# A change to a kernel

A Trainium2 kernel in Tile. Each change is traced through the code before it is run; then its result is given, and at the end why.

## The inputs

From the reference program:

~~~python
D_MODEL = 1024
BATCH = 1
SEQ = 512
DEPTH = 1
GRID_W = 64
CTX_LEN = 256
N_HEADS = 8
HEAD_DIM = 128
D_GDN = N_HEADS * HEAD_DIM
CONV_K = 5
GDN_CHUNK = 64
SGU_GROUPS = 8
SGU_GROUP_DIM = 128
D_SGU = SGU_GROUPS * SGU_GROUP_DIM
SGU_CHUNK = 128
ROWS_PER_CHUNK = SGU_CHUNK // GRID_W
N_EXPERT_GROUPS = 4
EXPERTS_PER_GROUP = 8
N_EXPERTS = N_EXPERT_GROUPS * EXPERTS_PER_GROUP
TOP_K = 2
D_EXPERT = 256
N_MOD = 6
EPS = 1e-6
COL_BETA = 3 * D_GDN
COL_A = COL_BETA + 2 * N_HEADS
COL_Z = COL_A + 2 * N_HEADS
COL_U = COL_Z + D_GDN
COL_V = COL_U + D_SGU
COL_GATE = COL_V + D_SGU
D_IN = COL_GATE + 2 * D_MODEL
kernel_name = 'hybrid_gdn_sgu_hmoe_dit_block'
~~~

The reference program's inputs, by name, type and shape:

~~~text
x: float32 [1, 512, 1024]
c: float32 [1, 1024]
ctx: float32 [1, 256, 1024]
c_ctx: float32 [1024]
ada_w: float32 [1, 1024, 6144]
ada_b: float32 [1, 6144]
norm_mix_g: float32 [1, 1024]
w_in: float32 [1, 1024, 8224]
conv_w: float32 [1, 5, 3072]
a_log: float32 [1, 2, 8]
dt_bias: float32 [1, 2, 8]
gdn_norm_g: float32 [1, 128]
sgu_ln_g: float32 [1, 1024]
sgu_ln_b: float32 [1, 1024]
sgu_w: float32 [1, 8, 128, 128]
sgu_b: float32 [1, 8, 128]
w_branch_a: float32 [1, 1024, 1024]
w_branch_b: float32 [1, 1024, 1024]
w_out: float32 [1, 1024, 1024]
norm_ffn_g: float32 [1, 1024]
router_group_w: float32 [1, 1024, 4]
router_group_b: float32 [1, 4]
router_expert_w: float32 [1, 1024, 32]
router_expert_b: float32 [1, 32]
expert_w1: float32 [1, 32, 1024, 256]
expert_w3: float32 [1, 32, 1024, 256]
expert_w2: float32 [1, 32, 256, 1024]
final_norm_g: float32 [1024]
~~~

## The kernel

This version passes the check below. Parts that the changes do not touch are left out, as marked.

~~~python
from contextlib import ExitStack
import numpy as np
import concourse.bass as bass
import concourse.tile as tile
from concourse import bass_utils, mybir
from concourse import bacc as _bacc
from concourse._compat import with_exitstack
F32 = mybir.dt.float32
F32R = mybir.dt.float32r
I32 = mybir.dt.int32
U32 = mybir.dt.uint32
AF = mybir.ActivationFunctionType
ALU = mybir.AluOpType
PSUM = bass.MemoryType.PSUM
DRAM = bass.MemoryType.DRAM
MUL, ADD, SUB = ALU.mult, ALU.add, ALU.subtract
D = 1024
KT = 8
T = 512
# ... lines 20 to 22 left out
NCC, NLC = 2, 4
NCH = NCC + NLC
NM, NML = 2 * NCH, 2 * NLC
CAP = 128
NS, NB, NW = 5, 15, 5
NR = 32 - NS
# ... lines 29 to 34 stand in the diff
    shape = list(ap.shape)
    idx = [slice(None)] * len(shape)
    idx.insert(axis, None)
    shape.insert(axis, n)
    return ap[tuple(idx)].to_broadcast(shape)
class K:
    def __init__(self, ctx, tc, I, O):
        self.ctx, self.tc, self.nc, self.I, self.O = ctx, tc, tc.nc, I, O
        self.q = 0
        self.chain, self.cpos, self.pace_of = [], 0, 4
    def pool(self, name, bufs=1, space=None, es=None):
        kw = {} if space is None else {"space": space}
        return (es or self.ctx).enter_context(self.tc.tile_pool(name=name, bufs=bufs, **kw))
    def mm3(self, ps, wh, wl, xh, xl, kts=KT, first=True, last=True):
        mm = lambda *a, **k: self.pace(self.nc.tensor.matmul(*a, **k))
        for kt in range(kts):
            mm(ps, wh(kt), xh(kt), start=first and kt == 0, stop=False)
# ... lines 52 to 58 stand in the diff
                               reason="order")
    def pace(self, mm):
        g = int(self.cpos // self.pace_of) - self.LAG
        self.cpos += 1
        if 0 <= g < len(self.chain):
            self.tc.add_manual_dep(mm.ins, self.chain[g].name,
                                   mybir.DependencyInfo(mybir.DependencyClass.NoSync, mybir.DependencyReason.DATA),
                                   reason="scan first")
        return mm
    def consts(self):
        nc, I = self.nc, self.I
        c, k = self.c, self.k
        self.ident = c.tile([128, 128], F32, name="ident")
        nc.gpsimd.memset(self.ident, 0.0)
        nc.gpsimd.affine_select(out=self.ident, in_=self.ident, compare_op=ALU.not_equal, fill=1.0,
# ... lines 74 to 77 left out
        nc.gpsimd.affine_select(out=self.mup, in_=self.ones, compare_op=ALU.is_ge, fill=0.0, base=0,
                                pattern=[[1, 128]], channel_multiplier=-1)
        self.mdn = c.tile([128, 128], F32, name="mdn")
        nc.gpsimd.affine_select(out=self.mdn, in_=self.ones, compare_op=ALU.is_ge, fill=0.0, base=0,
# ... lines 82 to 91 left out
    def split(self, hi, lo, src, lo_eng=None):
        nc = self.nc
        a = nc.scalar.copy(hi, src)
        b = (lo_eng or nc.vector).tensor_tensor(lo, src, hi.bitcast(F32), op=SUB)
# ... lines 96 to 103 left out
    def ada_end(self, r, ps, pool):
        nc = self.nc
        sb = pool.tile([128, 512], F32, tag="stage", bufs=2, name="ada_sb")
        self.ada_op = nc.scalar.copy(sb, ps)
        pt = self.ps.tile([128, 4, 128], F32, tag="wx", bufs=2, name="ada_pt")
        for j in range(4):
            nc.tensor.transpose(pt[:, j, :], sb[:, 128 * j:128 * j + 128], self.ident)
# ... lines 111 to 126 left out
    def rms_rows(self, xt, n, pool, pfx):
        nc = self.nc
        ps = self.ps.tile([128, 512], F32, tag="ms", bufs=2, name=pfx + "ss")
        acc = pool.tile([128, n], F32, name=pfx + "sum")
        for kt in range(KT):
            sq = acc if kt == 0 else pool.tile([128, n], F32, tag=pfx + "sq", bufs=3, name=pfx + "sq")
            nc.scalar.activation(sq, xt[:, kt, :], AF.Square)
            if kt:
                nc.vector.tensor_tensor(acc, acc, sq, op=ADD)
        nc.tensor.matmul(ps[:, :n], self.ones, acc, start=True, stop=True)
        r = pool.tile([128, n], F32, tag=pfx + "rstd", name=pfx + "rstd")
        nc.scalar.activation(r, ps[:, :n], AF.Sqrt, scale=1.0 / D, bias=self.eps[:, 0:1])
        nc.vector.reciprocal(r, r)
        return r
    def modulate(self, kt, xt, sc, sh, hi, lo, n, pool, pfx, dve, lo_eng):
# ... lines 142 to 145 left out
        else:
            nc.scalar.activation(h, xt[:, kt, :], AF.Identity, scale=sc[:, kt:kt + 1], bias=sh[:, kt:kt + 1])
        return self.split(hi[:, kt, :], lo[:, kt, :], h, lo_eng)
    def start(self):
        nc, I, c = self.nc, self.I, self.c
        es = ExitStack()
# ... lines 152 to 160 left out
        ps = self.ps.tile([128, 512], F32, tag="wx", bufs=2, name="ada_ps0")
# ... lines 162 to 170 left out
        for t, r in zip((ct, xt), rs):
# ... lines 172 to 176 left out
        for k in range(2):
            s = c.tile([128, KT], F32, name=f"sc{k}")
            op = nc.vector.scalar_tensor_tensor(s, m[:, k, 8:16], 1.0, self.gmix, op0=ADD, op1=MUL)
            scs.append(s)
        self.first = [(self.ada_op, op)]
        for kt in range(KT):
            self.modulate(kt, ct, scs[1], m[:, 1, 0:8], self.chi, self.clo, TC, sp, "c", True, nc.gpsimd)
            ops = self.modulate(kt, xt, scs[0], m[:, 0, 0:8], self.xhi, self.xlo, T, sp, "x", kt % 4 == 3, nc.vector)
            if kt == 0:
                self.first.append(ops)
        es.close()
    def wtile(self, src, n=128):
# ... lines 189 to 191 left out
        nc.sync.dma_start(raw, src)
        self.q += 1
        ops = self.split(wh, wl, raw, nc.gpsimd if self.q % 3 == 0 else nc.vector)
        if self.q <= 2:
            for op, first in zip(ops, self.first[self.q - 1]):
                self.after(op, first)
        return (lambda kt: wh[:, kt, :]), (lambda kt: wl[:, kt, :])
    def proj_x(self, w, ps, hi=None, lo=None):
# ... lines 200 to 204 left out
    def gates(self):
        nc, c = self.nc, self.c
        es = ExitStack()
# ... lines 208 to 210 left out
        pc = self.psc.tile([128, 256], F32, tag="wc", name="ba_c")
        self.proj_c(w, pc[0:48])
        self.proj_x(w, px[0:48])
        raw = gp.tile([48, TC + T], F32, name="ba_raw")
        nc.scalar.copy(raw[:, :TC], pc[0:48])
        nc.scalar.copy(raw[:, TC:], px[0:48])
        pt = self.ps.tile([128, NCH, 32], F32, tag="ms", bufs=2, name="ba_t")
        for n in range(NCH):
            nc.tensor.matmul(pt[:, n, :], raw[0:32, 128 * n:128 * n + 128], self.ident[0:32, 0:32], start=True, stop=True)
# ... lines 220 to 222 left out
        nc.vector.tensor_tensor(by_n(a), cols(0), bc(self.dtb, 1, NCH), op=ADD)
# ... lines 224 to 231 left out
        nc.scalar.activation(e, ab, AF.Exp, scale=-1.0)
# ... lines 233 to 250 left out
        nc.vector.tensor_tensor(g, sp, bc(na, 2, NCH), op=MUL)
        M = NP * NM
        gg = g.rearrange("p x n h -> p (x n h)")
        pg = self.ps.tile([128, 2, M], F32, tag="ms", bufs=2, name="pg")
        pl = self.ps.tile([128, 2 * M], F32, tag="ms", bufs=2, name="pl")
# ... lines 256 to 267 left out
        dl = gp.tile([128, 2, M], F32, name="dl")
        nc.vector.tensor_tensor(dl, pl.rearrange("p (d m) -> p d m", d=2), Gf, op=SUB)
        self.bdec = tile(c, "bdec")
        nc.scalar.activation(flat(self.bdec), dl, AF.Exp)
# ... lines 272 to 275 left out
        for i, t in enumerate((Gf, flat(eG))):
            pr = self.ps.tile([M, 2, 128], F32, tag="ms", bufs=2, name="pr")
            for k in range(2):
                nc.tensor.transpose(pr[:, k, :], t[:, k], self.ident)
            rs = gp.tile([M, 2, 128], F32, tag="rs", bufs=2, name="rs")
            nc.scalar.copy(rs, pr)
            nc.sync.dma_start(self.rowsd[i].rearrange("k m t -> m k t"), rs)
        es.close()
    def rows(self, i, k, q, m0):
        return bc(self.rowsd[i, k, NM * q + m0:NM * q + NM].rearrange("m t -> (m t)"), 0, 128)
    def conv(self, ps, n, ct, out, eng=None):
# ... lines 287 to 290 left out
        nc.scalar.activation(acc[:, :n], ps[:, :n], AF.Copy, scale=w(2))
# ... lines 292 to 296 left out
    def pair_front(self, q):
        nc, P, O, F = self.nc, self.hq[q % 2], self.hp, self.fp
# ... lines 299 to 302 left out
        gr = F.tile([128, 2, NM, 128], F32, tag="gr", name="gr")
        for d in range(2):
            nc.sync.dma_start(gr[:, d].rearrange("p m t -> p (m t)"), self.rows(0, d, q, 0))
        for d in range(2):
            nc.gpsimd.tensor_tensor(gr[:, d], gr[:, d], bc(self.G[:, d, q], 2, 128), op=SUB)
        E = gr[:, 1]
        nc.vector.tensor_tensor(E, gr[:, 0], gr[:, 1], op=ALU.min)
        nc.scalar.activation(E, E, AF.Exp)
        for kind, base in (("k", 8), ("v", 16), ("q", 0)):
            t = by_head({"k": kT, "q": qT, "v": vt}[kind])
            for h in range(2):
                ct = base + 2 * q + h
                w = self.wtile(self.I["win"][ct])
                if kind != "q":
                    pc = self.psc.tile([128, 256], F32, tag="wc", name="pc")
                    self.proj_c(w, pc)
                px = self.ps.tile([128, 512], F32, tag="wx", bufs=2, name="px")
                self.proj_x(w, px)
                if kind != "q":
                    self.conv(pc, TC, ct, t[:, 0:NCC, h, :])
# ... lines 323 to 326 left out
            if kind == "k":
                X, n1, cf = self.k_side(P, q, kT, gr, E)
            if kind == "v":
                for g in range(0, NM, 4):
                    pt = self.ps.tile([128, 4, 128], F32, tag="ms", bufs=2, name="ptv")
                    for j in range(4):
                        nc.tensor.transpose(pt[:, j, :], vt[:, g + j], self.ident)
                    nc.vector.tensor_tensor(vt[:, g:g + 4], pt, bc(n1[:, g:g + 4], 2, 128), op=MUL)
        Tm = self.inverse(q, gr[:, 0], X)
        ktok = O.tile([128, NM, 128], F32, tag="ktok", name="ktok")
        for g in range(0, NM, 4):
            pt = self.ps.tile([128, 4, 128], F32, tag="ms", bufs=2, name="pt")
            for j in range(4):
                nc.tensor.transpose(pt[:, j, :], kT[:, g + j], self.ident)
            nc.vector.tensor_copy(ktok[:, g:g + 4], pt)
        qd = O.tile([128, 2, NML, 128], F32, tag="qd", name="qd")
# ... lines 343 to 345 left out
        sq = O.tile([128, 2, NML, 128], F32, tag="S", name="sq")
        nc.scalar.activation(sq[:, 0], qT, AF.Square)
        ps = self.ps.tile([128, NML], F32, tag="ms", bufs=2, name="pss")
        for j in range(NML):
            nc.tensor.matmul(ps[:, j:j + 1], sq[:, 0, j, :], self.ones[:, 0:1], start=True, stop=True)
        cq = P.tile([128, NML], F32, tag="cq", name="cq")
        nc.vector.tensor_scalar(cq, ps, EPS, 128.0 * EPS, op0=ADD, op1=MUL)
        S = O.tile([128, 2, NML, 128], F32, tag="S", name="S")
        for g in range(0, NML, 4):
            pq = self.ps.tile([128, 4, 128], F32, tag="ms", bufs=2, name="pq")
# ... lines 356 to 358 left out
        nc.gpsimd.tensor_tensor(S[:, 1], S[:, 0], bc(self.mdn, 1, NML), op=MUL)
        nc.gpsimd.tensor_tensor(S[:, 0], S[:, 0], bc(self.mup, 1, NML), op=MUL)
        return dict(q=q, kT=kT, qd=qd, ktok=ktok, vtok=vt, T=Tm, S=S, cq=cq, cf=cf, st=[None, None])
    def k_side(self, P, q, kT, gr, E):
        nc = self.nc
        ss = P.tile([128, NM], F32, tag="ssk", name="ssk")
        for g in range(0, NM, 4):
            pt = self.ps.tile([128, 4, 128], F32, tag="ms", bufs=2, name="pks")
# ... lines 367 to 371 left out
        nc.scalar.activation(n1, ss, AF.Sqrt, bias=self.eps[:, 0:1])
        nc.vector.tensor_scalar(ss, ss, EPS, None, op0=ADD)
# ... lines 374 to 385 left out
            pk = self.ps.tile([128, 4, 128], F32, tag="ms", bufs=2, name="pk")
# ... lines 387 to 421 left out
    def inverse(self, q, L, td):
        nc = self.nc
        U = self.Tm[q % 2]
# ... lines 425 to 441 left out
        pq = self.ps.tile([128, NM, 32], F32, tag="ms", bufs=2, name="pqt")
# ... lines 443 to 450 left out
        pu = self.ps.tile([128, NM, 32], F32, tag="ms", bufs=2, name="pun")
# ... lines 452 to 457 left out
        put = self.ps.tile([128, NM, 32], F32, tag="ms", bufs=2, name="put")
# ... lines 459 to 472 left out
            pq = self.ps.tile([128, 8, 64], F32, tag="ms", bufs=2, name="pqh")
# ... lines 474 to 480 left out
            pu = self.ps.tile([128, 8, 64], F32, tag="ms", bufs=2, name="puh")
# ... lines 482 to 490 left out
    def scan_step(self, c, step, d):
# ... lines 492 to 498 left out
        ms = [2 * n, 2 * n + 1]
        hops = []
        pc = self.psc.tile([128, 2, 2, 128], F32, tag=f"ch{d}", bufs=1, name="pch")
# ... lines 502 to 515 left out
            i = nc.tensor.matmul(pv[:, h], c["T"][:, d, m, :], R[:, h], start=True, stop=True)
        hops.append(i.ins)
        ns = None
        if not last:
# ... lines 520 to 525 left out
            ns = P.tile([128, 2, 128], F32, tag=f"st{d}", bufs=2, name="ns")
# ... lines 527 to 558 left out
    def pair_out(self, c):
# ... lines 560 to 565 left out
        for g in range(2):
            sq = self.psc.tile([128, 4, 128], F32, tag="po", name="osq")
# ... lines 568 to 573 left out
        nc.gpsimd.tensor_tensor(o, o, bc(r, 2, 128), op=MUL)
# ... lines 575 to 589 left out
    def col_tile(self, tile_i, dst, func, scale=1.0):
# ... lines 591 to 595 left out
        nc.scalar.activation(t, px, func, scale=scale)
# ... lines 597 to 608 left out
    def sgu(self, bp, mp):
        nc, I = self.nc, self.I
# ... lines 611 to 623 left out
        for j in range(8):
# ... lines 625 to 627 left out
            for n in range(4):
                nc.tensor.transpose(pt[:, n, :], t[:, 128 * n:128 * n + 128], self.ident)
            nc.scalar.copy(v[:, j], pt)
            for n in range(4):
                nc.vector.bn_stats(st[:, n, j, :], v[:, j, n, :])
        for g in range(2):
            pr = self.ps.tile([128, 4, 128], F32, tag="ms", bufs=2, name="prs")
# ... lines 635 to 644 left out
        for n in range(4):
            nc.vector.tensor_scalar(v[:, :, n, :], v[:, :, n, :], mv[:, n, 0:1], rs[:, n:n + 1], op0=SUB, op1=MUL)
        for g in range(8):
            next(ada), next(ada)
            u = self.col_tile(TU + g, None, AF.Gelu_apprx_tanh)
            pm = self.ps.tile([128, 4, 128], F32, tag="ms", bufs=2, name="pmx")
# ... lines 651 to 653 left out
            nc.vector.scalar_tensor_tensor(t.rearrange("p (n q) -> p n q", n=4), pm, lng[:, g:g + 1],
                                           bc(t2[:, g, :], 1, 4), op0=MUL, op1=ADD)
# ... lines 656 to 658 left out
    def load_split(self, srcs, pool):
# ... lines 660 to 662 left out
        for k, src in enumerate(srcs):
            y = pool.tile([128, T], F32, tag="yl", bufs=2, name="yl")
            nc.scalar.dma_start(y, src)
            self.split(hi[:, k], lo[:, k], y)
        return hi, lo
    def branch(self, j, gate, wsrc, hi, lo, pool):
        nc = self.nc
        sg = pool.tile([128, 512], F32, tag="gv", bufs=2, name="sg")
        nc.sync.dma_start(sg, self.gd[gate])
# ... lines 672 to 676 left out
    def col_row(self, name, col, pool, rpool=None):
        nc = self.nc
        pt = self.ps.tile([8, 128], F32, tag="ms", bufs=2, name="pcr")
        nc.tensor.transpose(pt, col, self.ident)
        sb = pool.tile([8, 128], F32, tag="crs", bufs=2, name="crs")
        nc.scalar.copy(sb, pt)
        d = self.dp.tile([8, 128], F32, name=name + "d")
        nc.sync.dma_start(d, sb)
        row = (rpool or pool).tile([128, D], F32, name=name)
        nc.sync.dma_start(row, bc(d.rearrange("k p -> (k p)"), 0, 128))
        return row
    def load_wo(self, pool):
        nc = self.nc
        self.wo = []
        for kt in range(KT):
# ... lines 692 to 696 left out
            self.wo.append((wh, wl))
    def tail_rows(self, pool):
        nc, I = self.nc, self.I
# ... lines 700 to 709 left out
        nc.scalar.dma_start(br, bc(I["br"], 0, 128))
        w3 = pool.tile([128, KT, 36], F32, name="w3")
        nc.gpsimd.tensor_tensor(w3, wr, bc(self.mods[1][:, 0, 8:16], 2, 36), op=MUL)
        nc.gpsimd.tensor_tensor(wr, wr, bc(sc, 2, 36), op=MUL)
        pl = self.ps.tile([128, 36], F32, tag="ms", bufs=2, name="plc")
# ... lines 715 to 718 left out
    def tail_mix(self, RM, R3):
        nc, I, c = self.nc, self.I, self.c
        es = ExitStack()
# ... lines 722 to 733 left out
        xs = [load(n) for n in range(3)]
        self.load_parts(self.ER)
        for n in range(4):
            x1 = xs[n] if n < 3 else load(n)
            for h in range(2):
                po = (psq if n % 2 else self.ps).tile([128, 512], F32, tag="wx", bufs=2, name="pwo")
                ts = slice(128 * n, 128 * n + 128)
                cs = slice(512 * h, 512 * h + 512)
# ... lines 742 to 745 left out
            nc.scalar.dma_start(self.x1d[128 * n:128 * n + 128], x1)
            xT = op.tile([128, KT, 128], F32, tag="xT", bufs=1, name="xT")
            for g in range(2):
                pt = self.ps.tile([128, 4, 128], F32, tag="ms", bufs=2, name="pht")
                for j in range(4):
                    k = 4 * g + j
                    nc.tensor.transpose(pt[:, j, :], x1[:, 128 * k:128 * k + 128], self.ident)
                if g:
                    nc.vector.tensor_copy(xT[:, 4 * g:4 * g + 4, :], pt)
                else:
                    nc.scalar.copy(xT[:, 4 * g:4 * g + 4, :], pt)
            pl = self.ps.tile([128, 36], F32, tag="ms", bufs=2, name="plg")
            for kt in range(KT):
                nc.tensor.matmul(pl, xT[:, kt, :], wr[:, kt, :], start=kt == 0, stop=kt == KT - 1)
            ss = op.tile([128, 2], F32, tag="ss2", bufs=2, name="ss2")
            sq = psq.tile([128, D], F32, tag="sq", bufs=1, name="sqx")
            nc.scalar.activation(sq, x1, AF.Square, accum_out=ss[:, 0:1])
            self.norm = nc.scalar.activation(ss[:, 1:2], ss[:, 0:1], AF.Sqrt, scale=1.0 / D, bias=self.eps[:, 0:1])
            nc.vector.reciprocal(ss[:, 1:2], ss[:, 1:2])
            nc.vector.scalar_tensor_tensor(lg[:, n, :], pl, ss[:, 1:2], br, op0=MUL, op1=ADD)
            nc.gpsimd.tensor_tensor(x1, x1, m4, op=MUL)
            nc.vector.scalar_tensor_tensor(x1, x1, ss[:, 1:2], m3, op0=MUL, op1=ADD)
# ... lines 768 to 771 left out
        self.xs = self.pool("xs")
        self.eh = self.pool("eh")
        self.er2 = self.pool("er2")
        self.xst = self.xs.tile([128, KT, 2 * T + 64], F32, name="xst")
        R3.close()
        nc.gpsimd.memset(self.xst[:, :, 2 * T:], 0.0)
        self.load_parts(self.ER + self.ER2 - 4)
        self.route(lg)
    def route_tiles(self):
# ... lines 781 to 793 left out
        self.row = ep.tile([128, 128], F32, name="row")
        self.iot(self.row, [[1, 128]])
    def first_max(self, p, w, tag, out=None):
# ... lines 797 to 799 left out
        nc.vector.tensor_reduce(mx, p, axis=mybir.AxisListType.X, op=ALU.max)
        eq = rp.tile([128, 4, n], F32, name=tag + "e")
        nc.vector.tensor_tensor(eq, p, bc(mx, 2, n), op=ALU.is_equal)
        nc.vector.tensor_tensor(eq, eq, bc(w, 1, 4), op=MUL)
        if out is None:
            out = rp.tile([128, 4], F32, name=tag + "i")
        nc.vector.tensor_reduce(out, eq, axis=mybir.AxisListType.X, op=ALU.max)
        return mx, out, eq
    def route(self, lg):
        nc, c = self.nc, self.c
        es = ExitStack()
        with self.tc.using_default_side("right"):
            rp = self.rp = self.pool("rp", es=es)
        self.psm = self.pool("psm2", space=PSUM)
        X = mybir.AxisListType.X
        BF = mybir.dt.bfloat16
        iot, w8, we, thr, row = self.iot, self.w8, self.we, self.thr, self.row
# ... lines 817 to 819 left out
        nc.vector.tensor_tensor(geq, geq, bc(gi, 2, 4), op=ALU.is_equal)
        t4 = ap.tile([128, 4, 4, 8], F32, name="t4")
        nc.vector.tensor_tensor(t4, le, bc(geq, 3, 8), op=MUL)
        li = ap.tile([128, 4, 8], F32, name="li")
        nc.vector.tensor_reduce(li, t4.rearrange("p n g e -> p n e g"), axis=X, op=ADD)
        ei = ap.tile([128, 2, 4], F32, name="ei")
        l1, i1, eq = self.first_max(li, w8, "a", ei[:, 0])
        nc.vector.tensor_tensor(eq, eq, bc(i1, 2, 8), op=ALU.is_equal)
        nc.vector.scalar_tensor_tensor(li, eq, -3.0e38, li, op0=MUL, op1=ADD)
        l2, _, _ = self.first_max(li, w8, "b", ei[:, 1])
        nc.vector.scalar_tensor_tensor(ei, bc(gi, 1, 2), 8.0, ei, op0=MUL, op1=ADD)
        e8 = ei.rearrange("p k n -> p (k n)")
        OH = ap.tile([128, 8, 32], BF, name="OH")
        nc.vector.tensor_tensor(OH, bc(we, 1, 8), bc(e8, 2, 32), op=ALU.is_equal)
        LT = ap.tile([128, 8, 32], BF, name="LT")
        nc.vector.tensor_tensor(LT, bc(e8, 2, 32), bc(we, 1, 8), op=ALU.is_gt)
        pr = self.ps.tile([128, 4, 32], F32, tag="ms", bufs=2, name="prk")
        for n in range(4):
            ops = [(self.onesb if j < n else self.lt, OH[:, 4 * k + j]) for k in range(2) for j in range(n + 1)]
            ops += [(self.onesb, LT[:, i]) for i in range(8)]
            for i, (a, b) in enumerate(ops):
                nc.tensor.matmul(pr[:, n, :], a, b, start=i == 0, stop=i == len(ops) - 1)
        slot = rp.tile([128, 2, 4, 32], F32, name="slot")
        nc.vector.tensor_tensor(slot, OH.rearrange("p (k n) e -> p k n e", k=2), bc(pr, 1, 2), op=MUL)
        pos = rp.tile([128, 2, 4], F32, name="pos")
        nc.vector.tensor_reduce(pos, slot, axis=X, op=ADD)
        pc = self.ps.tile([128, 2, 32], F32, tag="ms", bufs=2, name="pct")
        for k, t in ((0, LT), (1, OH)):
            for i in range(8):
                nc.tensor.matmul(pc[:, k], self.onesb, t[:, i], start=i == 0, stop=i == 7)
        nc.scalar.copy(self.off, pc[:, 0])
        nc.scalar.copy(self.count, pc[:, 1])
        p8 = pos.rearrange("p k n -> p (k n)")
        ge = rp.tile([128, 8, 9], F32, name="ge")
        nc.vector.tensor_tensor(ge, bc(p8, 2, 9), bc(thr, 1, 8), op=ALU.is_ge)
        r8 = rp.tile([128, 8], F32, name="r8")
        nc.vector.tensor_reduce(r8, ge[:, :, 1:8], axis=X, op=ADD)
        nc.vector.scalar_tensor_tensor(r8, r8, -128.0, p8, op0=MUL, op1=ADD)
        ohr = rp.tile([128, 8, 128], BF, name="ohr")
        for i in range(0, 8, 4):
            nc.vector.tensor_tensor(ohr[:, i:i + 4], bc(row, 1, 4), bc(r8[:, i:i + 4], 2, 128), op=ALU.is_equal)
        ohj = rp.tile([128, 8, 8], F32, name="ohj")
        nc.gpsimd.tensor_tensor(ohj, ge[:, :, 0:8], ge[:, :, 1:9], op=SUB)
        jt = rp.tile([128, 2, 8, 8], BF, name="jt")
        for o in range(2):
            nc.gpsimd.tensor_tensor(jt[:, o], ohj, bc(self.tokn[:, o], 2, 8), op=MUL)
        ptk = self.ps.tile([128, 2, 8], F32, tag="ms", bufs=2, name="ptk")
# ... lines 867 to 869 left out
        nc.vector.tensor_reduce(tkf, ptk.rearrange("p o j -> p j o"), axis=X, op=ADD)
# ... lines 871 to 873 left out
        self.after(nc.vector.tensor_scalar(win, self.off, 2.0 * T - 64, None, op0=ALU.min), self.last)
        nc.vector.tensor_copy(self.offi, win[0:1])
        eg = rp.tile([128, 4, 4], F32, name="eg")
        self.after(nc.vector.tensor_tensor(eg, gl, bc(gm, 2, 4), op=SUB), self.last)
        nc.scalar.activation(eg, eg, AF.Exp)
        pg = rp.tile([128, 4], F32, name="pg_")
        nc.vector.tensor_reduce(pg, eg, axis=X, op=ADD)
        e2 = rp.tile([128, 4], F32, name="e2")
        self.after(nc.vector.tensor_tensor(e2, l2, l1, op=SUB), self.last)
        nc.scalar.activation(e2, e2, AF.Exp)
        nc.vector.scalar_tensor_tensor(pg, e2, 1.0, pg, op0=ADD, op1=MUL)
        nc.vector.reciprocal(self.gate[:, 0, :], pg)
        nc.vector.tensor_tensor(self.gate[:, 1, :], self.gate[:, 0, :], e2, op=MUL)
        kk = rp.tile([128, NR], F32, name="kk")
        self.after(nc.vector.scalar_tensor_tensor(kk, self.count[:, NS:], 32.0, we[:, NS:], op0=MUL, op1=ADD), self.last)
        rel = rp.tile([128, NR, NR], BF, name="rel")
        nc.vector.tensor_tensor(rel, bc(kk, 1, NR), bc(kk, 2, NR), op=ALU.is_gt)
        rank = rp.tile([128, NR], F32, name="rank")
        nc.vector.tensor_reduce(rank, rel, axis=X, op=ADD)
        nc.vector.tensor_tensor(rel[0:1], bc(self.thrr[0:1], 2, NR), bc(rank[0:1], 1, NR), op=ALU.is_equal)
        trr = rp.tile([1, NR, NR], F32, name="trr")
        def by_rank(i, t):
            nc.vector.tensor_tensor(trr, rel[0:1], bc(t, 1, NR), op=MUL)
            by = rp.tile([1, NR], F32, tag="by", name="by")
            nc.vector.tensor_reduce(by, trr, axis=X, op=ADD)
            nc.vector.tensor_copy(self.byi[i], by)
        by_rank(0, self.ids[0:1])
        for j in range(8):
            if j % 2 == 0:
                two = self.eraw_tile("xg", True).rearrange("p (k d) -> p k d", k=2)
            xg = two[:, j % 2]
            gather = nc.gpsimd.indirect_dma_start(out=xg, out_offset=None, in_=self.h2d,
                                                  in_offset=bass.IndirectOffsetOnAxis(ap=tki[:, j:j + 1], axis=0))
            pt = self.psm.tile([128, 8, 128], F32, tag="p2", bufs=2, name="pxt")
            for k in range(KT):
                nc.tensor.transpose(pt[:, k, :], xg[:, 128 * k:128 * k + 128], self.ident)
            nc.scalar.copy(self.xst[:, 0:4, 128 * j:128 * j + 128], pt[:, 0:4])
            nc.vector.tensor_copy(self.xst[:, 4:8, 128 * j:128 * j + 128], pt[:, 4:8])
        end = rp.tile([1, 32], F32, name="end")
        nc.gpsimd.tensor_tensor(end, self.off[0:1], win[0:1], op=SUB)
# ... lines 914 to 923 left out
        nc.vector.tensor_scalar(ce[:, NS:], rank, float(NB), None, op0=ALU.min)
        nc.vector.tensor_tensor(ce[:, NS:], ce[:, NS:], rank, op=ADD)
        nc.vector.tensor_scalar(de[:, NS:], ce[:, NS:], 64.0, float(CAP * NS), op0=MUL, op1=ADD)
        nc.vector.tensor_scalar(ce, de, float(CAP), None, op0=ADD)
        self.after(nc.gpsimd.tensor_tensor(de, de, win, op=SUB), gather)
        dl = rp.tile([128, 2, 8], F32, name="dl")
        for i, t in enumerate((de, ce)):
            nc.gpsimd.tensor_tensor(slot.rearrange("p k n e -> p (k n) e"), OH, bc(t, 1, 8), op=MUL)
            d = nc.vector.tensor_reduce(dl[:, i], slot.rearrange("p k n e -> p (k n) e"), axis=X, op=ADD)
            self.after(d, self.last)
        yrow = rp.tile([128, 8], F32, name="yrow")
        nc.vector.tensor_tensor(yrow, p8, dl[:, 0], op=ADD)
        past = rp.tile([128, 8], F32, name="past")
        nc.vector.tensor_tensor(past, yrow, dl[:, 1], op=ALU.is_ge)
# ... lines 938 to 944 stand in the diff
        BF = mybir.dt.bfloat16
        self.onesb = c.tile([128, 128], BF, name="onesb")
        nc.gpsimd.memset(self.onesb, 1.0)
        self.lt = c.tile([128, 128], BF, name="lt")
        nc.gpsimd.affine_select(out=self.lt, in_=self.onesb, compare_op=ALU.is_gt, fill=0.0, base=0,
                                pattern=[[1, 128]], channel_multiplier=-1)
        self.tokn = c.tile([128, 2, 8], F32, name="tokn")
# ... lines 952 to 957 stand in the diff
        self.cnti = c.tile([1, 32], I32, name="cnti")
        self.mxi = c.tile([1, NS - 1], I32, name="mxi")
        self.byi = [c.tile([1, NR], I32, name=f"byi{i}") for i in range(3)]
        self.posi = c.tile([128, 8], I32, name="posi")
        self.tki = c.tile([128, 8], I32, name="tki")
        self.ysort = self.dp.tile([YROWS + 2 * T, D], F32, name="ysort")
    def define_rows(self):
        nc = self.nc
        v = self.ysort[:BASE].rearrange("(e s r) d -> s r e d", s=4, r=32)
        u = self.ysort[BASE:YROWS].rearrange("(e s r) d -> s r e d", s=2, r=32)
        w = self.ysort[YROWS:].rearrange("(e r) d -> e r d", r=128)
# ... lines 969 to 975 stand in the diff
            i, self.nraw = self.nraw, self.nraw + 1
            second = self.er2 and (i < self.ER + self.ER2 or i % (self.ER + self.ER2) >= self.ER) and i >= self.ER
        if second:
            return self.er2.tile([128, 2048], F32, tag="eraw2", bufs=self.ER2, name=name)
        return self.er.tile([128, 2048], F32, tag="eraw", bufs=self.ER, name=name)
    def units(self):
        big = [(NS + r,) for r in range(NW)]
        small = [(NS + r, NS + r + 1) for r in range(NW, NR, 2)]
        self.U = [(0,)] + [(e, e + 1) for e in range(1, NS, 2)]
        while big or small:
            self.U += big[:1] + small[:2]
            big, small = big[1:], small[2:]
        ins = lambda u: [(e, k) for e in self.U[u] for k in range(2)]
        outs = lambda u: [(e, 2) for e in self.U[u]]
# ... lines 990 to 996 stand in the diff
        while self.loaded < min(n, 96):
            e, k = self.LOADS[self.loaded]
            r = self.eraw_tile("eraw")
            if e < NS:
                nc.sync.dma_start(r, self.I["we"][e, k])
            else:
                if e not in self.eid:
                    self.eid[e] = nc.values_load(self.byi[0][0:1, e - NS:e - NS + 1], engines=(mybir.EngineType.SP,),
                                                 min_val=NS, max_val=31, skip_runtime_bounds_check_because="an expert")
                nc.sync.dma_start(r, self.I["we"][bass.ds(self.eid[e], 1), k].rearrange("o p f -> (o p) f"))
            self.eraw[e, k] = r
            self.loaded += 1
    def window(self, es, past=0):
        nc = self.nc
        n = 128 // len(es)
        xw = self.eh.tile([128, KT, 128], F32, tag="exw", bufs=2, name="exw")
        for i, e in enumerate(es):
            src = self.offi[0:1, e:e + 1] if e < NS else self.byi[1][0:1, e - NS:e - NS + 1]
            o = nc.values_load(src, engines=(mybir.EngineType.DVE,), min_val=0, max_val=2 * T - 64,
                               skip_runtime_bounds_check_because="the windows lie inside the tile")
            nc.vector.tensor_copy(xw[:, :, n * i:n * i + n], self.xst[:, :, bass.ds(o + past, n)])
        return xw
    def unit_in(self, es, w, xw):
        nc, ew = self.nc, self.ew
        n = 128 // len(es)
        p13 = self.ps.tile([128, 512], F32, tag="wx", bufs=2, name="p13")
        for kt in range(KT):
            for i in range(len(es)):
                r = slice(n * i, n * i + n)
                kw = {} if n == 128 else dict(tile_position=(0, n * i))
                nc.tensor.matmul(p13[r], xw[:, kt, r], w[i][kt // 4][:, kt % 4, :], start=kt == 0, stop=kt == KT - 1, **kw)
        hid = ew.tile([128, 256], F32, tag="hid", bufs=1, name="hid")
        nc.scalar.activation(hid, p13[:, 0:256], AF.Silu)
        nc.vector.tensor_tensor(hid, hid, p13[:, 256:512], op=MUL)
        pt = self.ps.tile([128, 2, 128], F32, tag="ms", bufs=2, name="pht2")
        for j in range(2):
            nc.tensor.transpose(pt[:, j, :], hid[:, 128 * j:128 * j + 128], self.ident)
        hT = ew.tile([128, 2, 128], F32, tag="hT", bufs=self.HB, name="hT")
        nc.vector.tensor_copy(hT, pt)
        return hT
    def rows_of(self, e):
# ... lines 1038 to 1044 stand in the diff
        for h in range(2):
            for kt in range(2):
                for i in range(len(es)):
                    r = slice(n * i, n * i + n)
                    kw = {} if n == 128 else dict(tile_position=(0, n * i))
                    nc.tensor.matmul(p2[r, h, :], hT[:, kt, r], w2[i][:, kt, 512 * h:512 * h + 512],
# ... lines 1051 to 1056 stand in the diff
            for a, b in self.PIECES:
                if past <= a < past + n:
                    kw = dict(cond=m > a) if a else {}
                    nc.gpsimd.dma_start(self.ysort[row + a:row + b], y[n * i + a - past:n * i + b - past], **kw)
    def second(self, es, w, w2):
        src = self.mxi[0:1, es[0]:es[0] + 1] if es[0] < NS else self.byi[2][0:1, es[0] - NS:es[0] - NS + 1]
        m = self.nc.values_load(src, min_val=0, max_val=2 * T, skip_runtime_bounds_check_because="an expert has at most T tokens")
        with self.tc.If(m > 64):
# ... lines 1065 to 1087 stand in the diff
        nc.vector.tensor_reduce(mx, self.count[0:1, :], axis=mybir.AxisListType.X, op=ALU.max)
        v = nc.values_load(mx, min_val=0, max_val=T, skip_runtime_bounds_check_because="an expert has at most T tokens")
        with tc.If(v > 128):
            pidx = ew.tile([128, 1], F32, name="pidx")
            nc.gpsimd.iota(pidx, pattern=[[0, 1]], base=0, channel_multiplier=1, allow_small_or_imprecise_dtypes=True)
            dst = ew.tile([128, 3, 32], I32, name="dst")
            tkd = self.dp.tile([2 * T + 3 * 128 + 128, 1], I32, name="tkd")
            zt = ew.tile([128, 4], I32, name="zt")
            nc.vector.memset(zt, 0)
            nc.sync.dma_start(tkd[2 * T:].rearrange("(j p) o -> p (j o)", p=128), zt)
            nc.sync.dma_start(tkd[:2 * T].rearrange("(j p) o -> p (j o)", p=128), self.tki)
            for w in range(3):
                a = ew.tile([128, 32], F32, tag="ova", name="ova")
                nc.vector.tensor_scalar(a, self.count, pidx, -128.0 * (w + 1), op0=SUB, op1=ADD)
                nc.vector.tensor_scalar(a, a, 0.0, 1048576.0, op0=ALU.is_le, op1=MUL)
                nc.vector.tensor_tensor(a, a, self.off, op=ADD)
                nc.vector.tensor_scalar(a, a, pidx, 128.0 * (w + 1) + YROWS, op0=ADD, op1=ADD)
                nc.vector.tensor_copy(dst[:, w, :], a)
            cnt = ew.tile([1, 32], I32, name="cnt")
            nc.vector.tensor_copy(cnt, self.count[0:1, :])
            with tc.For_i(0, 32, 1) as e:
                v = nc.values_load(cnt[0:1, bass.ds(e, 1)], min_val=0, max_val=T,
                                   skip_runtime_bounds_check_because="an expert has at most T tokens")
                for w in range(3):
                    with tc.If(v > 128 * (w + 1)):
                        self.expert_dyn(e, w, dst, tkd)
    def expert_dyn(self, e, w, dst, tkd):
        nc, ew = self.nc, self.ew
        ET = mybir.EngineType
        o = nc.values_load(self.offi[0:1, bass.ds(e, 1)], engines=(ET.SP,), min_val=0, max_val=2 * T,
                           skip_runtime_bounds_check_because="a count of the 2 T assignments")
        di = ew.tile([128, 1], I32, tag="di", name="di")
        nc.vector.tensor_copy(di, dst[:, w, bass.ds(e, 1)])
        si = ew.tile([128, 1], I32, tag="dsi", name="dsi")
        nc.sync.dma_start(si, tkd[bass.ds(o + 128 * (w + 1), 128), :])
        raw = []
        for k in range(3):
            r = self.eraw_tile("draw")
            nc.sync.dma_start(r, self.I["we"][bass.ds(e, 1), k].rearrange("o p f -> (o p) f"))
            raw.append(r)
        xg = ew.tile([128, D], F32, tag="ey", bufs=self.EY, name="dxg")
        nc.gpsimd.indirect_dma_start(out=xg, out_offset=None, in_=self.h2d,
                                     in_offset=bass.IndirectOffsetOnAxis(ap=si, axis=0))
        buf = self.eraw_tile("dbuf").rearrange("p (k t) -> p k t", t=128)
        xT, hT = buf[:, 0:KT], buf[:, KT:KT + 2]
        for k in range(KT):
            pt = self.ps.tile([128, 128], F32, tag="ms", bufs=2, name="dpt")
            nc.tensor.transpose(pt, xg[:, 128 * k:128 * k + 128], self.ident)
            nc.vector.tensor_copy(xT[:, k, :], pt)
        p13 = self.ps.tile([128, 512], F32, tag="wx", bufs=2, name="dp13")
        for k in range(KT):
            nc.tensor.matmul(p13, xT[:, k, :], raw[k // 4][:, 512 * (k % 4):512 * (k % 4) + 512],
                             start=k == 0, stop=k == KT - 1)
        hid = ew.tile([128, 256], F32, tag="hid", bufs=1, name="dhid")
        nc.scalar.activation(hid, p13[:, 0:256], AF.Silu)
        nc.vector.tensor_tensor(hid, hid, p13[:, 256:512], op=MUL)
        for k in range(2):
            pt = self.ps.tile([128, 128], F32, tag="ms", bufs=2, name="dpt2")
            nc.tensor.transpose(pt, hid[:, 128 * k:128 * k + 128], self.ident)
            nc.vector.tensor_copy(hT[:, k, :], pt)
        y = ew.tile([128, D], F32, tag="ey", bufs=self.EY, name="dy")
        for h in range(2):
            p2 = self.ps.tile([128, 512], F32, tag="wx", bufs=2, name="dp2")
            for k in range(2):
                nc.tensor.matmul(p2, hT[:, k, :], raw[2][:, 1024 * k + 512 * h:1024 * k + 512 * h + 512],
                                 start=k == 0, stop=k == 1)
            nc.vector.tensor_tensor(y[:, 512 * h:512 * h + 512], p2, self.m5[:, 512 * h:512 * h + 512], op=MUL)
        nc.gpsimd.indirect_dma_start(out=self.ysort, out_offset=bass.IndirectOffsetOnAxis(ap=di, axis=0),
                                     in_=y, in_offset=None, bounds_check=YROWS + 2 * T - 1, oob_is_err=False)
    def combine_load(self):
        nc, I = self.nc, self.I
# ... lines 1159 to 1195 stand in the diff
        self.c = self.pool("const")
        self.ps = self.pool("psm", space=PSUM)
        L0, L1, L2, L3, L5, R1, R3 = (ExitStack() for _ in range(7))
        right = lambda: tc.using_default_side("right")
        self.wp = self.pool("wp", es=L1)
        self.hx = self.pool("hx", es=L0)
        self.k = self.pool("first", es=L5)
# ... lines 1203 to 1239 left out
        es = ExitStack()
# ... lines 1241 to 1270 left out
        self.x1d = self.dp.tile([T, D], F32, name="x1d")
        self.er = self.pool("er")
        self.eraw, self.parts, self.hids, self.loaded = {}, {}, {}, 0
        self.nraw, self.er2, self.eid = 0, None, {}
        self.units()
# ... lines 1276 to 1284 stand in the diff
         expert_w1, expert_w3, expert_w2, final_norm_g):
    A = lambda t: np.ascontiguousarray(np.asarray(t))
    cm = lambda t: A(np.asarray(t).T.reshape(KT, 128, -1).transpose(1, 0, 2))
    col = lambda v: A(np.asarray(v).reshape(-1, 128).T)
    tiles = lambda w: A(np.asarray(w).reshape(KT, 128, -1, 128).transpose(2, 1, 0, 3))
    w = np.asarray(w_in)[0]
    I = {}
# ... lines 1292 to 1321 left out
    I["fg"] = A(final_norm_g)
    w13 = np.concatenate([np.asarray(expert_w1)[0], np.asarray(expert_w3)[0]], 2)
    w13 = w13.reshape(32, 2, 4, 128, 512).transpose(0, 1, 3, 2, 4).reshape(32, 2, 128, 2048)
    w2 = np.asarray(expert_w2)[0].reshape(32, 2, 128, D).transpose(0, 2, 1, 3).reshape(32, 1, 128, 2048)
    I["we"] = np.concatenate([w13, w2], 1)
    return I
@with_exitstack
def tile_block(ctx: ExitStack, tc: tile.TileContext, I, O):
    K(ctx, tc, I, O).run()
# ... lines 1331 to 1333 left out
    I = {k: nc.dram_tensor(k, v.shape, F32, kind="ExternalInput").ap() for k, v in arrays.items()}
# ... lines 1335 to 1339 left out
~~~

## The check

Each version is built for the chip and then run in the instruction-level simulator with its race detector on. The run must end, and the outputs must be finite and agree with the reference within bounds. A version can fail by a data race, a semaphore race, a deadlock, NaN or inf, wrong values, a read of memory that it has not written, or a refusal by the build. The simulator fills memory that was never written with NaN and refuses most reads of bytes that still belong to an earlier tile. Tile gives a tile its slot at its first write; tiles of one tag take their slots in the order in which the code first writes them, while other ready work may be reordered; a deadlock over slots is found when the kernel is built.

## Change 1, to the kernel above

~~~diff
--- before.py
+++ after.py
@@ -29,6 +29,7 @@
 NL = NR - NB
 BASE = CAP * (NS + NB)
 YROWS = BASE + 64 * NL
+LAST = YROWS - 128
 EPS = 1e-6
 TZ, TU, TV, TG = 24, 32, 40, 48
 def bc(ap, axis, n):
@@ -52,7 +53,7 @@
             mm(ps, wh(kt), xl(kt), start=False, stop=False)
             mm(ps, wl(kt), xh(kt), start=False, stop=last and kt == kts - 1)
     ER, ER2, EY, HB = 8, 8, 4, 2
-    PIECES, XL = ((0, 32), (32, 48), (48, 64), (64, 96), (96, 128)), (3,)
+    PIECES = ((0, 32), (32, 48), (48, 64), (64, 96), (96, 128))
     PACE, LAG, LEAD = (4, 4, 4, 4), 2, (180, 120, 60, 60)
     def after(self, op, first):
         self.tc.add_manual_dep(op.ins, first.ins.name, mybir.DependencyInfo(mybir.DependencyClass.NoSync, mybir.DependencyReason.DATA),
@@ -938,7 +939,14 @@
         nc.vector.tensor_scalar(dl[:, 0], dl[:, 0], -1.0, float(YROWS), op0=MUL, op1=ADD)
         nc.vector.tensor_tensor(past, past, dl[:, 0], op=MUL)
         nc.vector.tensor_tensor(yrow, yrow, past, op=ADD)
+        nc.vector.tensor_scalar(self.rel, yrow, float(-LAST), None, op0=ADD)
+        nc.vector.tensor_scalar(past, yrow, float(LAST), None, op0=ALU.is_ge)
+        nc.vector.tensor_scalar(dl[:, 0], yrow, float(YROWS), None, op0=ALU.is_ge)
+        nc.vector.tensor_tensor(dl[:, 0], dl[:, 0], past, op=SUB)
+        nc.vector.tensor_scalar(dl[:, 0], dl[:, 0], 1.0, None, op0=ADD)
+        nc.vector.tensor_tensor(yrow, yrow, dl[:, 0], op=MUL)
         nc.vector.tensor_copy(self.posi, yrow)
+        nc.vector.tensor_tensor(self.gate2, self.gate.rearrange("p k n -> p (k n)"), dl[:, 0], op=MUL)
         es.close()
     def moe_setup(self):
         nc, c = self.nc, self.c
@@ -952,6 +960,8 @@
         for o, (pat, m) in enumerate((([[0, 8]], 1), ([[0, 2], [128, 4]], 0))):
             nc.gpsimd.iota(self.tokn[:, o], pattern=pat, base=0, channel_multiplier=m, allow_small_or_imprecise_dtypes=True)
         self.gate = c.tile([128, 2, 4], F32, name="gate")
+        self.gate2 = c.tile([128, 8], F32, name="gate2")
+        self.rel = c.tile([128, 8], F32, name="rel")
         self.count = c.tile([128, 32], F32, name="count")
         self.off = c.tile([128, 32], F32, name="off")
         self.offi = c.tile([1, 32], I32, name="offi")
@@ -969,7 +979,7 @@
         src = self.I["wo"][0:128]
         src4 = src.rearrange("(r e) d -> r e d", e=4)
         return [lambda b=b, e=e: nc.sync.dma_start(v[b, :, e:min(e + 4, NS + NB)], src4[:, :min(4, NS + NB - e)]) for b in range(1, 4) for e in range(0, NS + NB, 4)] + \
-            [lambda e=e: nc.sync.dma_start(u[1, :, e:min(e + 4, NL)], src4[:, :min(4, NL - e)]) for e in range(0, NL, 4)] + \
+            [lambda e=e: nc.sync.dma_start(u[1, :, e:min(e + 4, NL - 2)], src4[:, :min(4, NL - 2 - e)]) for e in range(0, NL - 2, 4)] + \
             [lambda e=e: nc.sync.dma_start(w[e], src) for e in range(2 * T // 128)]
     def eraw_tile(self, name, second=None):
         if second is None:
@@ -990,7 +1000,8 @@
         self.LOADS = ins(0)
         for u in range(1, len(self.U)):
             self.LOADS += ins(u) + outs(u - 1)
-        self.LOADS += outs(len(self.U) - 1)
+        n = len(self.U) - 1
+        self.LOADS = [p for p in self.LOADS if p[0] not in self.U[n] + self.U[n - 1] or p in ins(n - 1)] + outs(n - 1) + ins(n) + outs(n)
         self.LOADS.sort(key=lambda p: p[0] >= NS)
     def load_parts(self, n):
         nc = self.nc
@@ -1038,7 +1049,7 @@
         return self.nc.values_load(self.cnti[0:1, e:e + 1] if e < NS else self.byi[2][0:1, e - NS:e - NS + 1],
                                    engines=(mybir.EngineType.Pool,), min_val=0, max_val=2 * T,
                                    skip_runtime_bounds_check_because="an expert has at most T tokens")
-    def unit_out(self, es, w2, hT, past=0):
+    def unit_out(self, es, w2, hT, past=0, write=True):
         nc, ew = self.nc, self.ew
         n = 128 // len(es)
         p2 = self.psm.tile([128, 2, 512], F32, tag="p2", bufs=2, name="p2")
@@ -1051,6 +1062,8 @@
                                      start=kt == 0, stop=kt == 1, **kw)
         y = ew.tile([128, D], F32, tag="ey", bufs=self.EY, name="ey")
         nc.vector.tensor_tensor(y, p2.rearrange("p a b -> p (a b)"), self.m5, op=MUL)
+        if not write:
+            return y
         for i, e in enumerate(es):
             m = self.rows_of(e)
             row = CAP * e if e < NS + NB else BASE + 64 * (e - NS - NB)
@@ -1065,23 +1078,32 @@
             self.unit_out(es, w2, self.unit_in(es, w, self.window(es, 64)), 64)
     def experts(self):
         done, cur, xw = 0, None, self.xst[:, :, 0:128]
-        for u in range(len(self.U) + 1):
+        second = lambda e, k: self.eraw.pop((e, k)).rearrange("p (k c) -> p k c", k=2)
+        first = lambda es: [[self.eraw.pop((e, k)).rearrange("p (k c) -> p k c", k=4) for k in range(2)] for e in es]
+        for u in range(len(self.U)):
             self.load_parts(done + self.ER + self.ER2)
             last, cur = cur, None
-            if u < len(self.U):
+            if u < len(self.U) - 1:
                 es = self.U[u]
-                w = [[self.eraw.pop((e, k)).rearrange("p (k c) -> p k c", k=4) for k in range(2)] for e in es]
+                w = first(es)
                 cur = es, w, self.unit_in(es, w, xw)
-                if u + 1 < len(self.U):
-                    xw = self.window(self.U[u + 1])
+                xw = self.window(self.U[u + 1])
                 done += 2 if len(es) == 1 else 0
             if last:
                 es, w, hT = last
-                w2 = [self.eraw.pop((e, 2)).rearrange("p (k c) -> p k c", k=2) for e in es]
+                w2 = [second(e, 2) for e in es]
                 self.unit_out(es, w2, hT)
                 done += 1 if len(es) == 1 else 6
                 if len(es) == 2 and es[0] < NS + NB:
                     self.second(es, w, w2)
+        self.load_parts(96)
+        self.combine_load()
+        self.overflow()
+        self.combine_first()
+        es = self.U[-1]
+        hT = self.unit_in(es, first(es), xw)
+        self.combine_rows()
+        self.combine_last(self.unit_out(es, [second(e, 2) for e in es], hT, write=False))
     def overflow(self):
         nc, tc, ew = self.nc, self.tc, self.ew
         mx = ew.tile([1, 1], I32, name="mx")
@@ -1159,37 +1181,48 @@
         row = self.xst.rearrange("p k t -> p (k t)")
         self.xs4 = [row[:, D * n:D * n + D] for n in range(4)]
         self.gr = row[:, 4 * D:5 * D]
-        self.res_load([n for n in range(5) if n not in self.XL])
-    def res_load(self, ns, first=None):
-        for n in ns:
-            i = self.nc.sync.dma_start(*((self.xs4[n], self.x1d[128 * n:128 * n + 128]) if n < 4 else (self.gr, bc(self.I["fg"], 0, 128))))
-            if first:
-                self.after(i, first)
-    def combine(self):
-        nc, ew = self.nc, self.ew
-        gr, xs = self.gr, self.xs4
+        for n in range(4):
+            nc.sync.dma_start(self.xs4[n], self.x1d[128 * n:128 * n + 128])
+        nc.sync.dma_start(self.gr, bc(I["fg"], 0, 128))
+    def combine_first(self):
+        nc = self.nc
+        self.yk = []
         for n in range(4):
             y = self.eraw_tile("yk").rearrange("p (k d) -> p k d", k=2)
             for k in range(2):
-                g = nc.gpsimd.indirect_dma_start(out=y[:, k, :], out_offset=None, in_=self.ysort,
-                                                 in_offset=bass.IndirectOffsetOnAxis(ap=self.posi[:, 4 * k + n:4 * k + n + 1], axis=0))
-                if n == 0 and k == 0:
-                    self.res_load(self.XL, g)
-            a, x = y[:, 0, :], xs[n]
-            nc.vector.scalar_tensor_tensor(a, a, self.gate[:, 0, n:n + 1], x, op0=MUL, op1=ADD)
-            nc.vector.scalar_tensor_tensor(a, y[:, 1, :], self.gate[:, 1, n:n + 1], a, op0=MUL, op1=ADD)
+                nc.gpsimd.indirect_dma_start(out=y[:, k, :], out_offset=None, in_=self.ysort,
+                                             in_offset=bass.IndirectOffsetOnAxis(ap=self.posi[:, 4 * k + n:4 * k + n + 1], axis=0))
+            self.yk.append(y)
+        wt = self.eraw_tile("wt").rearrange("p (i t) -> p i t", t=128)
+        pw = self.ps.tile([128, 4, 128], F32, tag="ms", bufs=2, name="pwt")
+        for n in range(4):
+            for k in range(2):
+                i = 4 * k + n
+                nc.vector.tensor_scalar(wt[:, i], self.row, self.rel[:, i:i + 1], self.gate[:, k, n:n + 1], op0=ALU.is_equal, op1=MUL)
+            nc.vector.tensor_tensor(wt[:, n], wt[:, n], wt[:, 4 + n], op=ADD)
+            nc.tensor.transpose(pw[:, n, :], wt[:, n], self.ident)
+        self.wt = wt[:, 8:12]
+        nc.scalar.copy(self.wt, pw)
+    def combine_rows(self):
+        nc = self.nc
+        for n, (y, x) in enumerate(zip(self.yk, self.xs4)):
+            a = y[:, 0, :]
+            nc.vector.scalar_tensor_tensor(a, a, self.gate2[:, n:n + 1], x, op0=MUL, op1=ADD)
+            nc.vector.scalar_tensor_tensor(a, y[:, 1, :], self.gate2[:, 4 + n:5 + n], a, op0=MUL, op1=ADD)
+    def combine_last(self, yl):
+        nc, ew = self.nc, self.ew
+        for n, (y, x) in enumerate(zip(self.yk, self.xs4)):
+            a, sq = y[:, 0, :], y[:, 1, :]
+            pc = self.psm.tile([128, 2, 512], F32, tag="p2", bufs=2, name="pcl")
+            for h in range(2):
+                nc.tensor.matmul(pc[:, h, :], self.wt[:, n], yl[:, 512 * h:512 * h + 512], start=True, stop=True)
+            nc.vector.tensor_tensor(a, a, pc.rearrange("p a b -> p (a b)"), op=ADD)
             ss = ew.tile([128, 2], F32, tag="fss", bufs=2, name="fss")
-            nc.scalar.activation(y[:, 1, :], a, AF.Square, accum_out=ss[:, 0:1])
+            nc.scalar.activation(sq, a, AF.Square, accum_out=ss[:, 0:1])
             nc.scalar.activation(ss[:, 1:2], ss[:, 0:1], AF.Sqrt, scale=1.0 / D, bias=self.eps[:, 0:1])
-            (nc.gpsimd if n < 3 else nc.vector).tensor_tensor(x, a, gr, op=MUL)
             nc.vector.reciprocal(ss[:, 1:2], ss[:, 1:2])
-            for h in range(2):
-                hs = slice(512 * h, 512 * h + 512)
-                if h:
-                    nc.vector.tensor_scalar(a[:, hs], x[:, hs], ss[:, 1:2], None, op0=MUL)
-                else:
-                    nc.scalar.activation(a[:, hs], x[:, hs], AF.Copy, scale=ss[:, 1:2])
-            nc.sync.dma_start(self.O["out"][128 * n:128 * n + 128], a)
+            nc.vector.scalar_tensor_tensor(x, a, ss[:, 1:2], self.gr, op0=MUL, op1=MUL)
+            nc.sync.dma_start(self.O["out"][128 * n:128 * n + 128], x)
     def run(self):
         nc, tc = self.nc, self.tc
         self.dp = self.pool("dram", space=DRAM)
@@ -1276,9 +1309,6 @@
         self.tail_mix(RM, R3)
         self.ew = self.pool("ew")
         self.experts()
-        self.combine_load()
-        self.overflow()
-        self.combine()
 def pack(x, c, ctx, c_ctx, ada_w, ada_b, norm_mix_g, w_in, conv_w, a_log, dt_bias, gdn_norm_g,
          sgu_ln_g, sgu_ln_b, sgu_w, sgu_b, w_branch_a, w_branch_b, w_out, norm_ffn_g,
          router_group_w, router_group_b, router_expert_w, router_expert_b,
~~~

### Trace

1. Hunks in order.
- `LAST = YROWS - 128`: a new constant.
- `XL` goes, and with it the late residual load.
- Route: `self.rel`, `self.gate2` and a masked `yrow` are computed on VectorE.
- Setup: two `[128, 8]` tiles in `c`.
- `define_rows`: the filler for `u[1]` stops at `NL - 2`.
- `units`: the tail of `LOADS` is reordered.
- `unit_out`: `write=False` returns `y`.
- `experts`: the last unit moves out of the loop. `combine_load`, `overflow` and `combine_first` come before its `unit_in`.
- `combine` is split in three: `yk` and `wt` from `eraw_tile`, `pw` in tag "ms", `pc` in tag "p2".
- `run` drops the three calls.

2. Constants. NS=5, NB=15, NR=27, so NL=12. BASE=128·20=2560, YROWS=2560+64·12=3328 and LAST=3200. `big` is experts 5 to 9. `small` is the pairs (10,11) to (30,31), eleven of them. U holds 3 units, then five groups of three, then one pair, which makes 19. U[18]=(30,31), whose rows start at 2560+64·10=3200. That equals LAST, so the 128 rows of the last unit are exactly 3200 to 3327.

3. Does the mask pick those rows? `dl` = (yrow≥3328) − (yrow≥3200) + 1. For 100 it is 1, for 3250 it is 0, for 3400 it is 1. A masked `yrow` becomes 0 and `gate2` becomes 0. Row 0 is written by expert 0's first piece, because `cond` is given only `if a`, so the gather reads written bytes. `rel` is taken before the masking: 3250 gives 50, while 3400 gives 200 and matches no value if `row` counts 0 to 127 (`self.iot` is not shown). The arithmetic closes. The VectorE read-after-write steps on `dl` and `yrow` get their waits from Tile.

4. Are the unfilled rows read? `u[1, :, e:min(e+4, 10)]` runs for e=0, 4, 8, and the last trip covers 8 to 9. Rows of experts 30 and 31 have neither writer nor filler now. The only gather uses `posi`, whose values in 3200..3327 have become 0. No read reaches them.

5. Numbering of `LOADS`, with n=18. The comprehension removes the parts of units 17 and 18 except `ins(17)`, then appends `outs(17)`, `ins(18)`, `outs(18)`. Counting back from 96: `outs(18)` = 94, 95; `ins(18)` = 90 to 93; `outs(17)` = 88, 89; `outs(16)` = 86, 87; `ins(17)` = 82 to 85. The list still has 96 entries. The stable sort moves only e<NS forward, which leaves the tail alone.

6. Slots of those tiles. `eraw_tile` without `second` uses i = `nraw`, and the "xg" calls pass True and do not count. For i≥16 the tile goes to `er2` when i % 16 ≥ 8. Tiles 80 to 87 (remainders 0 to 7) are in "eraw"; 88 to 95 (remainders 8 to 15) are in "eraw2", which has `bufs=self.ER2`, that is 8. So the eight slots of "eraw2" hold `outs(17)` and all six parts of unit 18.

7. When are they all loaded? At u=18, `done` counts everything through unit 16, 96−12=84 parts, and 84+16=100 is cut to 96. So tiles 90 to 95 are written before the loop ends, and `load_parts(96)` adds none. In the loop's last trip `cur` is None and `unit_out` of unit 17 reads 88 and 89. Their slots become free. Tiles 90 to 95 are popped only by `first(es)` and `second(e, 2)` after `overflow()` and `combine_first()`.

8. What does `overflow` ask for? `for w in range(3)` is a Python loop inside `For_i`, so `expert_dyn` is traced three times, each with three "draw" tiles and one "dbuf". `nraw` starts at 96. w=0 takes 96 to 99 and w=1 takes 100 to 103, remainders 0 to 7, all in "eraw", where tiles 80 to 87 are finished. w=2 takes 104 to 107, remainders 8 to 11, in "eraw2".

9. Can w=2 get four slots in "eraw2"? Two are free, those of 88 and 89. Six still belong to unit 18. Tile 104 (`raw[0]`) takes one and 105 (`raw[1]`) the other. Tile 106 (`raw[2]`) must wait for a release.
- Tiles 104 and 105 are released after the `p13` matmuls, which read `xT` from `buf`, tile 107. Tile 107 is first written after 106 and has no slot either. So neither can be released first.
- Tiles 90 to 93 are released after the matmuls of `unit_in(es, first(es), xw)`, which stand after the whole `with tc.If(v > 128)`. Tiles 94 and 95 are released later still.

10. Could the scheduler run the last `unit_in` ahead of the block? Its `p13` is a tile of tag "wx" in `self.ps`, and the overflow's `dp13` and `dp2` are earlier tiles of that tag, so they must be first written before it. The instructions inside an `If` are one unit that does not interleave with what is outside. So the release needed by tile 106 lies behind the block that needs it. Whether an expert has more than 128 tokens at run time does not matter: slots are given when the kernel is built. The old order ran `overflow` after every weight tile had been read, so all eight "eraw2" slots could be had. This is a cycle over slots.

11. Would a hidden `eraw_tile` call shift the remainders? None is printed between `self.nraw` being set and `load_parts`. The forecast rests on the printed counting.

12. Remaining places. `yk` is tiles 108 to 111, again "eraw2"; without the block they could wait for the last `unit_in`, since `unit_in` reads no `yk`. `wt` is tile 112 in "eraw", where slots are free after the block. In "ms" the tile `pw` is read by a ScalarE copy and then released, so `pht2` can follow.

13. `pc` in `combine_last` is `[128, 2, 512]`, two banks, and each matmul writes 512 fp32, within the one-bank limit that the Trainium skill's page "PSUM — Partial Sum Buffer" gives. The `tensor_tensor` reading `pc` has one PSUM input, which that page allows. `self.row` comes from a pool whose opening lines are left out, so its lifetime cannot be settled here.

14. `y` with `write=False` is tag "ey", four buffers; the overflow's "dxg" and "dy" come before it and are done by then. `res_load` has no caller left. The result rows `x` are in `xst`, whose last window read, `self.window(self.U[u + 1])` at u=17, precedes the residual loads; Tile orders the overwrite. Nothing else fails.

15. Weighing. The algebra, the reordered loads and the new operands hold. The certain fault is the request for four "eraw2" slots in the third `expert_dyn` while six of eight are held by unit 18, whose readers come after the block. It is met when the slots are assigned, before any simulation, on every input. The forecast is a deadlock found by the build.

Verdict before the run: it deadlocks (chance of passing: 7 in 100).

### Result

The version deadlocked.

~~~text
DeadlockException: Deadlock detected!
Tile draw_9950 (needed by I-9748, BassTileConditionalBlock from kernel.py::1112) is waiting for a slot of tag 'eraw2' of pool 'er2' (bufs=8); only 6 of that tag's slots are held (by eraw_9587, eraw_9592, eraw_9594, eraw_9648, eraw_9707, eraw_9709), but this control-flow block can't start until as many are free as its body uses.
If the tiles on a line above must be live at the same time, raise bufs= for their tag or give some of them another tag.
  line 1366, in kernel: with tile.TileContext(nc, schedule_with_timeline_sim=True) as tc:
~~~

## Trying a fix

Steps 8 and 9 found it: draw_9950 belongs to the third `expert_dyn`, the block needs four "eraw2" slots, and the six holders are tiles 90 to 95. The overflow tiles must stay in "eraw", whose eight slots are all finished with, so `second=False` suffices and the new order stays.

~~~diff
--- before.py
+++ after.py
@@ -1145,5 +1145,5 @@
         raw = []
         for k in range(3):
-            r = self.eraw_tile("draw")
+            r = self.eraw_tile("draw", False)
             nc.sync.dma_start(r, self.I["we"][bass.ds(e, 1), k].rearrange("o p f -> (o p) f"))
             raw.append(r)
@@ -1151,5 +1151,5 @@
         nc.gpsimd.indirect_dma_start(out=xg, out_offset=None, in_=self.h2d,
                                      in_offset=bass.IndirectOffsetOnAxis(ap=si, axis=0))
-        buf = self.eraw_tile("dbuf").rearrange("p (k t) -> p k t", t=128)
+        buf = self.eraw_tile("dbuf", False).rearrange("p (k t) -> p k t", t=128)
         xT, hT = buf[:, 0:KT], buf[:, KT:KT + 2]
         for k in range(KT):
~~~

Each `expert_dyn` needs four of eight "eraw" slots, and the third reuses the first's, as the "ey" tiles already do. The overflow no longer advances `nraw`, so `yk` becomes tiles 96 to 99 and `wt` tile 100, five slots of "eraw". Two risks could be hidden: a gather check over all of `ysort`, whose rows from `LAST` to `YROWS` are unwritten, and the lifetime of `self.row`. They lower the chance moderately. Chance of passing: 72 in 100.

The patched version passed the check.

The pass confirms that the block builds with its 12 tiles in "eraw", and that neither risk named in the forecast, the unwritten rows of `ysort` or the lifetime of `self.row`, stopped the check; it was not run on a chip. The patch cures the fault. It gives up the "eraw2" slots for the third `expert_dyn`, which now waits for slots of the first. Calling `overflow()` after the last `unit_out` would also leave it the "eraw2" slots, but `y`, which `combine_last` reads, would then hold one of the four "ey" slots across the block, and the gathers of `combine_first` read the rows of `ysort` that `overflow()` writes, so they would have to move behind it too, which would undo part of the new order.

## Why change 1 failed

The rule comes from the message: this control-flow block can't start until as many slots of the tag are free as its body uses. A tile whose readers stand behind the block and cannot run ahead of it must therefore not hold a slot that the block needs.

Before the change `overflow()` followed the whole `experts` loop, so every expert weight tile had been read when the block asked for its slots.

On a chip. The build stops while the instructions are being ordered, so no program exists and nothing reaches a chip.

The trace in hindsight. The forecast was right. Steps 8 and 10 decided it.

Step 9 is false in its detail: "Tile 104 (`raw[0]`) takes one and 105 (`raw[1]`) the other". By the message the block does not start until as many slots are free as its body uses, so neither was placed.

Step 4's "No read reaches them" agrees with the patched version, which passed with the rows from `LAST` to `YROWS` unwritten. Step 13 left the lifetime of `self.row` to omitted lines; the pass shows that its late read is accepted.

To carry over. When a conditional block is moved ahead of the last reads of weight tiles, number the tiles of a rotating tag and compare the slots its whole body needs with those still held by tiles whose readers stand after it.
